# A change to a kernel

A Trainium2 kernel in raw Bass. Each change is traced through the code before it is run; then its result is given, and at the end why.

## The inputs

From the reference program:

~~~python
D_MODEL = 1024
BATCH = 1
SEQ = 512
DEPTH = 1
CHUNK = 64
EPS = 1e-6
ADA_PARTS = 6
M_HEADS = 4
M_HEAD_DIM = 256
M_WIDTH = M_HEADS * M_HEAD_DIM
CONV_WIDTH = 4
F_BIAS_LO = 3.0
F_BIAS_HI = 6.0
D_HEADS = 4
D_QK_DIM = 128
D_V_DIM = 2 * D_QK_DIM
D_QK_WIDTH = D_HEADS * 2 * D_QK_DIM
D_V_WIDTH = D_HEADS * D_V_DIM
Q_BLOCK = 128
IN_WIDTH = 2 * M_WIDTH + M_WIDTH + M_WIDTH + 2 * M_HEADS + 2 * D_QK_WIDTH + D_V_WIDTH + 2 * D_MODEL
P_HEADS = 8
N_KEYS = 128
N_EXPERTS = N_KEYS * N_KEYS
P_TOPK = 16
P_QUERY_DIM = 256
P_HALF = P_QUERY_DIM // 2
P_TOKEN_BLOCK = 128
kernel_name = "hybrid_mlstm_diffattn_peer_block"
_drawn_inputs = setup_inputs
def setup_inputs(seed: int = 0) -> dict:
    key = jax.random.key(seed)
    ks = jax.random.split(key, 26)
    f32 = jnp.float32
    def nrm(k, shape, scale):
        return jax.random.normal(k, shape, f32) * scale
    def gain(k, width):
        return 1.0 + nrm(k, (DEPTH, width), 0.05)
    f_bias = jnp.linspace(F_BIAS_LO, F_BIAS_HI, M_HEADS, dtype=f32)
    b_if = jnp.concatenate([nrm(ks[9], (DEPTH, M_HEADS), 0.1),
                            f_bias + nrm(ks[10], (DEPTH, M_HEADS), 0.1)], axis=-1)
    return {
        "x": nrm(ks[0], (BATCH, SEQ, D_MODEL), 1.0),
        "c": nrm(ks[1], (BATCH, D_MODEL), 1.0),
        "w_ada": nrm(ks[2], (DEPTH, D_MODEL, ADA_PARTS * D_MODEL), 0.5 * D_MODEL ** -0.5),
        "b_ada": nrm(ks[3], (DEPTH, ADA_PARTS * D_MODEL), 0.01),
        "g_pre_mix": gain(ks[4], D_MODEL),
        "g_post_mix": gain(ks[5], D_MODEL),
        "g_pre_ffn": gain(ks[6], D_MODEL),
        "g_post_ffn": gain(ks[7], D_MODEL),
        "w_in": nrm(ks[8], (DEPTH, D_MODEL, IN_WIDTH), D_MODEL ** -0.5),
        "b_if": b_if,
        "conv_w": nrm(ks[11], (DEPTH, CONV_WIDTH, 2 * M_WIDTH), CONV_WIDTH ** -0.5),
        "conv_b": nrm(ks[12], (DEPTH, 2 * M_WIDTH), 0.01),
        "m_head_gain": gain(ks[13], M_WIDTH),
        "lam_q1": nrm(ks[14], (DEPTH, D_QK_DIM), 0.1),
        "lam_k1": nrm(ks[15], (DEPTH, D_QK_DIM), 0.1),
        "lam_q2": nrm(ks[16], (DEPTH, D_QK_DIM), 0.1),
        "lam_k2": nrm(ks[17], (DEPTH, D_QK_DIM), 0.1),
        "d_head_gain": gain(ks[18], D_V_WIDTH),
        "w_br_m": nrm(ks[19], (DEPTH, M_WIDTH, D_MODEL), M_WIDTH ** -0.5),
        "w_br_d": nrm(ks[20], (DEPTH, D_V_WIDTH, D_MODEL), D_V_WIDTH ** -0.5),
        "w_out": nrm(ks[21], (DEPTH, D_MODEL, D_MODEL), D_MODEL ** -0.5),
        "w_query": nrm(ks[22], (DEPTH, D_MODEL, P_HEADS * P_QUERY_DIM), D_MODEL ** -0.5),
        "sub_keys": nrm(ks[23], (DEPTH, P_HEADS, 2, N_KEYS, P_HALF), P_HALF ** -0.5),
        "expert_u": nrm(ks[24], (DEPTH, N_EXPERTS, D_MODEL), D_MODEL ** -0.5),
        "expert_v": nrm(ks[25], (DEPTH, N_EXPERTS, D_MODEL), (P_HEADS * P_TOPK) ** -0.5),
    }
def setup_inputs(seed=0):
    import zlib
    import numpy as np
    out = dict(_drawn_inputs(seed))
    spreads = {}
    factors = {'g_post_ffn': 4.135, 'conv_b': 7.845}
    for name, (base, spread) in spreads.items():
        noise = np.random.default_rng([zlib.crc32(name.encode()), seed]).standard_normal(out[name].shape)
        drawn = base * np.exp(spread * noise) if base else spread * noise
        out[name] = jnp.asarray(drawn.astype(out[name].dtype))
    for name, factor in factors.items():
        out[name] = (out[name] * factor).astype(out[name].dtype)
    return out
~~~

## The kernel

This version passes the check below. Parts that the changes do not touch are left out, as marked.

~~~python
import math
from contextlib import ExitStack
import numpy as np
import concourse.bass as bass
from concourse import mybir
F32 = mybir.dt.float32
F32R = mybir.dt.float32r
U32 = mybir.dt.uint32
ALU = mybir.AluOpType
ACT = mybir.ActivationFunctionType
AX_X = mybir.AxisListType.X
P = 128
D = 1024
T = 512
KD = D // P
NT = T // P
EPS = 1e-6
HEADS = 4
DH = 256
# ... lines 20 to 22 left out
PH = 8
NK = 128
TOPK = 16
HALVES = 2
GC = 256
LAM_INIT = 0.8 - 0.6 * math.exp(-0.3 * 0)
NEG = -3.0e38
# ... lines 30 to 34 left out
def wait(eng, sem, value):
    if isinstance(value, int) and value <= 0:
        return
    eng.wait_ge(sem, value)
# ... lines 39 to 52 left out
class Alloc:
    sems = []
    def __init__(self, nc, tag):
        self.nc, self.tag, self.stack = nc, tag, ExitStack()
# ... lines 57 to 61 left out
    def sb(self, name, shape, dt=F32):
        return self.stack.enter_context(self.nc.sbuf_tensor(f"{self.tag}_{name}", shape, dt))
    def ps(self, name, shape, dt=F32):
        return self.stack.enter_context(self.nc.psum_tensor(f"{self.tag}_{name}", shape, dt))
    def sem(self, name):
        Alloc.sems.append(self.nc.alloc_semaphore(f"{self.tag}_{name}"))
        return Alloc.sems[-1]
# ... lines 69 to 73 left out
    Alloc.sems = []
def as_f32(ap):
    return ap.bitcast(F32)
# ... lines 77 to 94 left out
        raw = al.sb("raw", [P, groups, KD, GC])
# ... lines 96 to 104 left out
        ps = [al.ps(f"ps{i}", [P, T]) for i in range(4)]
# ... lines 106 to 108 left out
        landed = [al.sem(f"landed{i}") for i in range(groups)]
# ... lines 110 to 113 left out
        summed, meaned, powed, normed, turned, modded, hi_done, even_lo, odd_lo = map(
            al.sem, ("summed", "meaned", "powed", "normed", "turned", "modded", "hi_done", "even_lo", "odd_lo"))
        w = columns(A["w_ada"][0])
        block = al.block()
# ... lines 118 to 245 left out
    def __init__(self, al):
        self.raw = [al.sb(f"raw{i}", [P, KD, GC]) for i in range(2)]
        self.landed = [al.sem(f"landed{i}") for i in range(2)]
        self.loads = 0
# ... lines 250 to 252 left out
def project_block(nc, tag, slots, sections, make, ada=None, following=None, ahead=None):
    with Alloc(nc, tag) as al:
        raw, landed, base = slots.raw, slots.landed, 16 * slots.loads
        whi = [al.sb(f"whi{i}", [P, KD, GC], F32R) for i in range(2)]
        wlo = [al.sb(f"wlo{i}", [P, KD, GC], F32R) for i in range(2)]
        bank = [al.ps(f"bank{i}", [P, 512]) for i in range(4)]
        part_hi, part_lo = al.sem("part_hi"), al.sem("part_lo")
        w_hi, w_lo, units = al.sem("w_hi"), al.sem("w_lo"), al.sem("units")
        freed = [al.sem(f"freed{i}") for i in range(4)]
        al.freed = freed
# ... lines 263 to 270 left out
        for kind, groups, load, operand in sections:
# ... lines 272 to 275 left out
        parts = [slice(k, k + 2) for k in range(0, KD, 2)]
        block = al.block()
# ... lines 278 to 302 left out
        def _(pool):
            for kind, groups, load, operand, gb, ub, per in plan:
                for it in pairs(pool, groups // 2, gb == 0):
                    for s in range(2):
                        if isinstance(it, int) and gb + 2 * it + s == 0:
                            continue
                        pool.wait_ge(w_hi, gb + 2 * it + s + 1)
                        pool.tensor_tensor(wlo[s][:], raw[s][:], as_f32(whi[s][:]), ALU.subtract).then_inc(w_lo, 1)
# ... lines 311 to 389 left out
        def _(act):
            empty_scalar(act, view(act), units)
def w_group(w, col0, step=GC):
    v = columns(w)
    def load(sp, it, s):
        return v[:, :, bass.ds(settled(sp, col0 + it * 2 * GC + s * step), GC)]
    return load
# ... lines 397 to 439 left out
def mlstm_block(nc, con, qk, v, out_gate, gates, y_hi, y_lo):
    H = HEADS
# ... lines 442 to 467 left out
        block = al.block()
# ... lines 469 to 627 left out
    def load(sp, it, s):
        return branch[:, :, bass.ds(it * GC, GC)] if s else gates[:, :, bass.ds(gate_col + it * GC, GC)]
    return load
def gated_branch_block(nc, tag, slots, load, hT, y, merged, following, m_hl=None, ada=None):
# ... lines 632 to 662 left out
        def scalar(act, units_of, units):
            seen = {}
            for sec, it, s, c, u, bank, freed in units_of:
                if s:
                    continue
                act.wait_ge(units, u + 1)
                wait(act, freed_bank(2 + c), it)
                act.activation(sg[c][:], bank[:], ACT.Sigmoid).then_inc(freed, 1)
# ... lines 671 to 675 left out
        def vector(dve, units_of, units):
            for sec, it, s, c, u, bank, freed in units_of:
                if sec == 1:
                    dve.wait_ge(units, u + 1)
                    dve.tensor_copy(v[:, c, bass.ds(2 * it + s, 1), 0:DH],
                                    bank[:, 0:DH].rearrange("p (a d) -> p a d", a=1)).then_inc(freed, 1)
        def scalar(act, units_of, units):
            for sec, it, s, c, u, bank, freed in units_of:
                if sec == 0:
                    act.wait_ge(units, u + 1)
                    act.activation(qk[:, bass.ds(4 * it + 2 * s + c, 1), :],
                                   bank[:].rearrange("p (a t) -> p a t", a=1), ACT.Copy).then_inc(freed, 1)
# ... lines 688 to 711 left out
        block = al.block()
        @block.tensor
        def _(pe):
            def scores(n):
                h, j = steps[n]
                wait(pe, p_done, 2 * (n - 1))
                for c in range(2):
                    pe.matmul(ps_s[n % 2][c][:, 0:(j + 1) * P], qk[:, 2 * h + c, j * P:(j + 1) * P],
                              qk[:, 8 + 2 * h + c, 0:(j + 1) * P], start=True, stop=True).then_inc(s_done, 1)
# ... lines 721 to 772 left out
        def _(pool):
            for n in range(N):
                pool.wait_ge(ms_done, n + 1)
                wait(pool, y_done, n - 1)
                pool.tensor_tensor(rstd[n % 2][:], ms[n % 2][:], con.pow_half[:, 0:1], ALU.pow).then_inc(pow_done, 1)
# ... lines 778 to 829 left out
    def make(al):
        def vector(dve, units_of, units):
            for sec, it, s, c, u, bank, freed in units_of:
                if c % 2 == 0:
                    dve.wait_ge(units, u + 1)
                    dve.tensor_copy(y[:, c, bass.ds((2 * it + s) * GC, GC)], bank[:, 0:GC]).then_inc(freed, 1)
        def scalar(act, units_of, units):
            for sec, it, s, c, u, bank, freed in units_of:
                if c % 2:
                    act.wait_ge(units, u + 1)
                    act.activation(y[:, c, bass.ds((2 * it + s) * GC, GC)], bank[:, 0:GC], ACT.Copy).then_inc(freed, 1)
        return vector, scalar
    project_block(nc, "proj_o", slots, [("N", 4, w_group(A["w_out"][0], 0), lambda s: m_hl)], make)
def middle_block(nc, con, x_src, y, x1, hi, lo, slots, following):
    with Alloc(nc, "mid") as al:
# ... lines 845 to 852 left out
        ps = [al.ps(f"ps{i}", [P, P]) for i in range(2)]
# ... lines 854 to 861 left out
        block = al.block()
        @block.sync
        def _(sp):
            for t in range(NT):
                sp.dma_start(x[:, t], x_src[t * P:(t + 1) * P, :]).then_inc(x_in[t], 16)
            slots.load_ahead(sp, following)
            for t in range(NT):
                sp.wait_ge(sum_done, t + 1)
                sp.dma_start(x1[t * P:(t + 1) * P, :], x[:, t]).then_inc(stored, 16)
            sp.wait_ge(stored, 16 * NT)
# ... lines 872 to 898 left out
        def _(pool):
            for n in range(2):
                pool.wait_ge(ms_done, n + 1)
                pool.tensor_tensor(rstd[n][:], ms[n][:], con.pow_half[:, 0:NT], ALU.pow).then_inc(pow_done, 1)
            for k in range(1, KD, 2):
                pool.wait_ge(hi_done, k + 1)
                pool.tensor_tensor(lo[:, k], h[:, k % HBUF], as_f32(hi[:, k]), ALU.subtract).then_inc(odd_lo, 1)
        @block.tensor
        def _(pe):
# ... lines 908 to 915 left out
            for k in range(KD):
                wait(pe, modded, k - 3)
                for t in range(NT):
                    mm = pe.transpose(ps_h[k % 4][:, t * P:(t + 1) * P], xn[:, t, k * P:(k + 1) * P], con.ident[:])
# ... lines 920 to 925 left out
        def _(dve):
# ... lines 927 to 958 left out
class Consts:
    def __init__(self, al):
# ... lines 961 to 971 left out
def mixer(nc, con, slots, A, hT, x1):
    x = A["x"].rearrange("b s d -> (b s) d")
    with Alloc(nc, "mix") as al:
# ... lines 975 to 986 left out
        with Alloc(nc, "mhl") as am:
# ... lines 988 to 992 left out
            recycle_semaphores(nc, slots.landed)
            middle_block(nc, con, x, y, x1, *hT, slots, w_group(A["w_query"][0], 0))
class Ring:
    def __init__(self, al, slots):
        self.tile = [slots.raw[i // 2][:, (i % 2) * KD // 2:(i % 2 + 1) * KD // 2, :].rearrange("p k n -> p (k n)")
                     for i in range(U_RING)]
# ... lines 999 to 1061 stand in the diff
        self.acc = al.sb("acc", [P, D])
        self.idx = al.sb("idx", [P, SLOTS], U32)
        self.gate, self.dots, self.raw, self.coef = [al.sb(n, [P, SLOTS]) for n in ("gate0", "dots", "raw", "coef")]
        self.u_row_in, self.v_row_in = [[al.sem(f"{n}_row_in{i}") for i in range(ROWS)] for n in "uv"]
        self.idx_done, self.dot_done, self.raw_done, self.coef_done, self.acc_done = map(
            al.sem, ("idx_done", "dot_done", "raw_done", "coef_done", "acc_done"))
    def fetch(self, pool, r, u_table, v_table):
        at = bass.IndirectOffsetOnAxis(ap=self.idx[:, r:r + 1], axis=0)
# ... lines 1070 to 1080 left out
    def weigh(self, act, r):
# ... lines 1082 to 1084 left out
        act.activation(self.coef[:, r:r + 1], self.raw[:, r:r + 1], ACT.Copy,
                       scale=self.gate[:, r:r + 1]).then_inc(self.coef_done, 1)
    def add(self, dve, r):
        v = self.rows[:, r % ROWS, D:2 * D]
        dve.wait_ge(self.v_row_in[r % ROWS], 16 * (r // ROWS + 1))
        dve.wait_ge(self.coef_done, r + 1)
        if r == 0:
            dve.tensor_scalar(self.acc[:], v, self.coef[:, 0:1], None, ALU.mult).then_inc(self.acc_done, 1)
        else:
# ... lines 1094 to 1107 stand in the diff
    left, over = SLOTS - r, NEXP - 8
    for n in range(over):
        if (n + 1) * left // over > n * left // over:
            outside[n].append(r)
            r += 1
    assert r == SLOTS
    return inside, outside
IN_AT, OUT_AT = slots_of_steps()
RING = U_RING
def act_of(slot):
# ... lines 1118 to 1130 stand in the diff
            ap = spare[:, taken[0]:taken[0] + size]
            taken[0] += size
# ... lines 1133 to 1152 stand in the diff
             "hi_done", "lo_done", "u_done", "gelu_done", "chosen", "exp_done", "sub_done",
             "pool_step", "keys_done", "slots_t", "slots_done", "hot_done", "g_done", "staged", "sum_inv", "is_rank",
             "is_row"))
        vhi, vlo = [[al.sb(f"{n}{i}", [P, D], F32R) for i in range(RING)] for n in ("vhi", "vlo")]
        whi, wlo = [[al.sb(f"{n}{i}", [P, TD], F32R) for i in range(RING)] for n in ("whi", "wlo")]
        wt, yg = [al.sb(f"wt{i}", [P, TD]) for i in range(2)], [al.sb(f"yg{i}", [P, 512]) for i in range(4)]
# ... lines 1159 to 1164 left out
        (vhi_done, vlo_done, wt_done, whi_done, wlo_done, used, x_in, ss_done, chain_done, pow_done, yg_done, dve_sum,
         pool_sum, stored, ss0_done, ms0_done, pow0_done, y0_done, sum0_done) = map(al.sem, (
             "vhi_done", "vlo_done", "wt_done", "whi_done", "wlo_done", "used", "x_in", "ss_done", "chain_done",
             "pow_done", "yg_done", "dve_sum", "pool_sum", "stored", "ss0_done", "ms0_done", "pow0_done", "y0_done",
             "sum0_done"))
# ... lines 1170 to 1178 stand in the diff
                if n >= 4:
                    sp.wait_ge(lo_done, n - 3)
                    sp.dma_start(raw[n % U_RING], u[n * P:(n + 1) * P, :]).then_inc(landed[n % U_RING], 16)
                    sp.wait_ge(gelu_done, n - 3)
                    sp.dma_start(acts[(n - 4) * P:(n - 3) * P, :], act_t[n % 4][:]).then_inc(kept[n % 4], 16)
# ... lines 1184 to 1188 left out
            def flush(gi, h, piece):
                tok = gi * (G_STEPS * G_TOK) + h * 8 * G_TOK
                rows = slice(piece * NK // 4, (piece + 1) * NK // 4)
# ... lines 1192 to 1203 left out
            for n in range(NEXP, NEXP + 4):
                m, rows = n - NEXP, slice((n - NEXP) * P, (n - NEXP + 1) * P)
# ... lines 1206 to 1212 left out
            for n in range(RING, NEXP):
                s, rows = n % RING, slice(n * P, (n + 1) * P)
# ... lines 1215 to 1231 left out
        def _(pe):
            def every(n, s):
# ... lines 1234 to 1236 left out
                for k in range(KD):
                    for a, m in ((uhi, hT[0]), (uhi, hT[1]), (ulo, hT[0])):
                        mm = pe.matmul(ps_u[s % 2][:, 0:TD], a[s % 2][:, k, :], m[:, k, P:T], start=(i == 0),
                                       stop=(i == 3 * KD - 1))
                        i += 1
                mm.then_inc(u_done, 1)
            def turn_slots(tt):
# ... lines 1244 to 1250 stand in the diff
                m = G_STEPS * gi + q
                pe.wait_ge(hot_done, m + 1)
                for b in range(2):
                    wait(pe, staged, 2 * m + b - 1)
                    for k in range(4):
                        mm = pe.matmul(ps_g[b][:, k, :], hot_j[q % 2][:, 4 * b + k, :], hot_i[q % 2][:, 4 * b + k, :],
                                       start=True, stop=True)
# ... lines 1258 to 1265 stand in the diff
                for q in range(G_STEPS):
                    every(N_HOT0 + G_STEPS * gi + q, q)
                    gates(gi, q)
# ... lines 1269 to 1271 left out
            for it in pairs(pe, NEXP // RING, True, True):
                for s in range(RING):
# ... lines 1274 to 1277 left out
                    for t in range(ND):
                        ts = slice(t * P, (t + 1) * P)
                        for i, (w, m) in enumerate(((whi, vhi), (whi, vlo), (wlo, vhi))):
                            for h in range(2):
                                mm = pe.matmul(out[t][h][:], w[s][:, ts], m[s][:, h * 512:(h + 1) * 512],
# ... lines 1283 to 1285 left out
        def _(act):
# ... lines 1287 to 1290 left out
            def every(n):
# ... lines 1292 to 1298 left out
                act.activation(act_t[n % 4][:], ps_u[n % 2][:, 0:TD], ACT.Gelu).then_inc(gelu_done, 1)
            def gates(gi, q):
                m = G_STEPS * gi + q
                for b in range(2):
# ... lines 1303 to 1305 left out
                    t0 = (q % 8) * G_TOK + 4 * b
                    act.activation(stage[q // 8][:, :, t0:t0 + 4], ps_g[b].rearrange("p t i -> p i t"),
                                   ACT.Copy).then_inc(staged, 1)
# ... lines 1309 to 1316 stand in the diff
            act.wait_ge(flushed[0], 64 * (N_HOT // G_STEPS))
            act.wait_ge(flushed[1], 64 * (N_HOT // G_STEPS))
            for n in range(NEXP):
# ... lines 1320 to 1322 left out
                act.activation(vhi[s][:], v[s], ACT.Copy).then_inc(vhi_done, 1)
                act.wait_ge(wt_done, n + 1)
                act.activation(whi[s][:], wt[n % 2][:], ACT.Copy).then_inc(whi_done, 1)
# ... lines 1326 to 1337 left out
        def _(pool):
# ... lines 1339 to 1342 left out
            def pick_keys(tt):
                if tt == 1:
                    pool.wait_ge(got.idx_done, 1)
                else:
                    wait(pool, slots_t, tt - 1)
# ... lines 1348 to 1354 stand in the diff
                        pool.wait_ge(pool_step, step[0])
                        chain(pool.tensor_tensor(pick[c][:, :, 0:w], pick[c][:, :, 0:w], pick[c][:, :, w:2 * w],
                                                 ALU.add))
                    pool.wait_ge(pool_step, step[0])
                    pool.tensor_tensor(flat(key[c]).unsqueeze(2), pick[c][:, :, 0:1], pick[c][:, :, 1:2],
                                       ALU.add).then_inc(keys_done, 1)
            pick_keys(0)
            pool.wait_ge(got.idx_done, 1)
# ... lines 1363 to 1378 left out
        def _(dve):
# ... lines 1380 to 1382 left out
            def at(tt, k):
                dve.wait_ge(chosen, STAGES * tt + k)
            def top8(out, src, tt, k, count):
                for x in range(count):
                    op = dve.max(out=out(x), in_=src(x))
                op.then_inc(chosen, 1)
                at(tt, k)
            def where(out, vals, src, tt, k, count):
                for x in range(count):
                    op = dve.max_index(out=out(x), in_max=vals(x), in_values=src(x))
                op.then_inc(chosen, 1)
                at(tt, k)
            def strike(out, vals, src, tt, k, count):
                for x in range(count):
                    op = dve.match_replace(out=out(x), in_to_replace=vals(x), in_values=src(x), imm_value=NEG)
# ... lines 1398 to 1463 stand in the diff
                    op = dve.tensor_copy(slot[i][:, (tt - 1) * P:tt * P], ps_g[0][:, i, :])
                op.then_inc(slots_done, 1)
            def gates(m):
                wait(dve, g_done, 2 * (m - 1))
                shape = [P, G_TOK, NK]
                keys = con.iota[:].unsqueeze(1).to_broadcast(shape)
                i_s, j_s, g_s = [slot[x][:, m * G_TOK:(m + 1) * G_TOK].unsqueeze(2).to_broadcast(shape) for x in range(3)]
                dve.tensor_tensor(hot_i[m % 2][:], keys, i_s, ALU.is_equal).then_inc(is_row, 1)
# ... lines 1472 to 1475 left out
            for n in range(NEXP):
                if n == N_HOT0:
                    copy_slots(NT - 1)
                    dve.wait_ge(slots_done, ND)
                if N_HOT0 <= n < N_HOT0 + N_HOT:
# ... lines 1481 to 1488 stand in the diff
                    for r in IN_AT[n]:
                        got.dot(dve, r, con.h0[:])
            dve.wait_ge(flushed[1], 64 * (N_HOT // G_STEPS))
            for n in range(NEXP):
# ... lines 1493 to 1497 left out
                dve.tensor_tensor(vlo[s][:], v[s], as_f32(vhi[s][:]), ALU.subtract).then_inc(vlo_done, 1)
# ... lines 1499 to 1522 left out
            for m in range(2 * ND):
                t, half = m // 2, slice(m % 2 * 512, (m % 2 + 1) * 512)
                if m % 2:
                    wait(dve, pool_sum, t - 1)
                dve.scalar_tensor_tensor(out=yg[m % 4][:], in0=out[t][m % 2][:], scalar=rstd[:, t:t + 1],
                                         in1=con.row_b[:, half], op0=ALU.mult, op1=ALU.mult).then_inc(yg_done, 1)
                if m % 2 == 0:
                    dve.wait_ge(yg_done, m + 1)
                    dve.tensor_tensor(x[:, t + 1, half], x[:, t + 1, half], yg[m % 4][:], ALU.add).then_inc(dve_sum, 1)
def experts(nc, con, slots, ring, A, hT, x1, acts, gmat, out):
    with Alloc(nc, "experts") as al:
        hot = [al.sb(f"hot{i}", [P, G_TOK, NK]) for i in range(4)]
# ... lines 1535 to 1554 stand in the diff
    acts = nc.dram_tensor("act_scratch", (NK * NK, TD), F32, kind="Internal").ap()
    gmat = nc.dram_tensor("gate_scratch", (NK * NK, TD), F32, kind="Internal").ap()
    with Alloc(nc, "con") as al:
        con = Consts(al)
        hT = al.sb("h_hi", [P, KD, T], F32R), al.sb("h_lo", [P, KD, T], F32R)
        slots = Slots(al)
        head_block(nc, con, slots, A, A["x"].rearrange("b s d -> (b s) d"), *hT)
        mixer(nc, con, slots, A, hT, x1)
        ring = Ring(al, slots)
# ... lines 1564 to 1567 left out
def kernel(**inputs):
# ... lines 1569 to 1579 left out
    rows = np.ascontiguousarray(np.asarray(inputs["expert_u"])[0])
# ... lines 1581 to 1587 left out
~~~

## The check

Each version is built for the chip and then run in the instruction-level simulator with its race detector on. The run must end, and the outputs must be finite and agree with the reference within bounds. A version can fail by a data race, a semaphore race, a deadlock, NaN or inf, wrong values, a read of memory that it has not written, or a refusal by the build. The simulator fills memory that was never written with NaN and refuses most reads of bytes that still belong to an earlier tile. The race detector takes semaphore waits and drains, with what follows from them, as order. Queue order serves between TensorE's matmuls and transposes, except in the row-tile case below; on another engine it does not order a compute instruction's write after an earlier compute instruction's read, whatever the distance. It also counts as data races, when nothing orders them, two engines on one PSUM bank and 32-partition quadrant, reads included; two matmuls from different row tiles of one tiling mode into one bank and quadrant; and two Pool instructions in which different Q7 cores both read or both write the same 16 partitions, the cores being counted from each operand's start partition. A wait on an engine's compute instruction covers its earlier compute instructions. Most reads of SBUF or PSUM bytes last written under another tensor's name are refused, padding included.

## Change 1, to the kernel above

~~~diff
--- before.py
+++ after.py
@@ -999,63 +999,166 @@
         self.u_in, self.v_in, self.ag_in = [[al.sem(f"{n}{i}") for i in range(U_RING)] for n in ("u_in", "v_in", "ag_in")]
     def load_u(self, sp, A, s, n):
         sp.dma_start(self.tile[s], A["expert_u"][bass.ds(n * P, P), :]).then_inc(self.u_in[s], 16)
-U_RING, R_STEPS, G_STEPS, G_TOK = 4, 12, 16, 8
+U_RING, R_STEPS, G_STEPS, G_TOK = 4, 8, 16, 8
 TD = T - P
 ND = TD // P
 SLOTS = PH * TOPK
 ROWS = 4
 NEXP = NK
-def query_block(nc, slots, ring, A, hT, qry, keys, keys_in):
-    def ahead(sp):
-        for i in range(2):
-            half = A["sub_keys"][0][i * PH // 2:(i + 1) * PH // 2]
-            sp.dma_start(keys[i][:], half.rearrange("h c n d -> n (h c) d")).then_inc(keys_in, 16)
-        for s in range(U_RING):
-            ring.load_u(sp, A, s, s)
-    def make(al):
-        def vector(dve, units_of, units):
-            for sec, it, s, c, u, bank, freed in units_of:
-                pass
-        def scalar(act, units_of, units):
-            for sec, it, s, c, u, bank, freed in units_of:
-                act.wait_ge(units, u + 1)
-                act.activation(qry[:, bass.ds(4 * it + 2 * s + c, 1), :],
-                               bank[:].rearrange("p (a t) -> p a t", a=1), ACT.Copy).then_inc(freed, 1)
-        return vector, scalar
-    project_block(nc, "query", slots, [("T", 8, w_group(A["w_query"][0], 0), lambda s: hT)], make, ahead=ahead)
-def scores_block(nc, con, qry, keys, keys_in, sc):
-    HC = PH * HALVES
-    with Alloc(nc, "scores") as al:
+class Routing:
+    def __init__(self, ai, store):
+        flat = store.rearrange("p a b -> p (a b)")
+        self.taken = 0
+        def part(shape, dt=F32):
+            size = shape[0] * shape[1]
+            ap = flat[:, self.taken:self.taken + size]
+            self.taken += size
+            if dt != F32:
+                ap = ap.bitcast(dt)
+            return ap.rearrange("p (a b) -> p a b", b=shape[1])
+        self.top = [part([HC, TOPK]) for t in range(NT)]
+        self.ix = [part([HC, TOPK], U32) for t in range(NT)]
+        self.sc = [part([NT * HALVES, NK]) for i in range(2)]
+        self.struck = part([NT * HALVES, NK])
+        self.kept, self.found, self.searched = map(ai.sem, ("kept", "found", "searched"))
+    def search(self, dve, h, piece):
+        sc, struck, lo8, hi8 = self.sc[h % 2], self.struck, slice(0, 8), slice(8, 16)
+        each = [(x, self.top[x // HALVES][:, HALVES * h + x % HALVES, :], self.ix[x // HALVES][:, HALVES * h + x % HALVES, :])
+                for x in range(NT * HALVES)]
+        if piece == 0:
+            dve.wait_ge(self.kept, 2 * h + 2)
+            for x, top, ix in each:
+                op = dve.max(out=top[:, lo8], in_=sc[:, x, :])
+            op.then_inc(self.found, 1)
+        elif piece == 1:
+            dve.wait_ge(self.found, 4 * h + 1)
+            for x, top, ix in each:
+                op = dve.max_index(out=ix[:, lo8], in_max=top[:, lo8], in_values=sc[:, x, :])
+            op.then_inc(self.found, 1)
+        elif piece == 2:
+            dve.wait_ge(self.found, 4 * h + 2)
+            for x, top, ix in each:
+                op = dve.match_replace(out=struck[:, x, :], in_to_replace=top[:, lo8], in_values=sc[:, x, :],
+                                       imm_value=NEG)
+            op.then_inc(self.found, 1)
+        else:
+            dve.wait_ge(self.found, 4 * h + 3)
+            for x, top, ix in each:
+                op = dve.max(out=top[:, hi8], in_=struck[:, x, :])
+            op.then_inc(self.found, 1)
+            dve.wait_ge(self.found, 4 * h + 4)
+            for x, top, ix in each:
+                op = dve.max_index(out=ix[:, hi8], in_max=top[:, hi8], in_values=struck[:, x, :])
+            op.then_inc(self.searched, 1)
+HC = PH * HALVES
+PIECES, LATE_HEADS = 4, 2
+def query_block(nc, con, slots, ring, A, hT, qry, keys, rt):
+    with Alloc(nc, "query") as al:
+        raw, landed, base = slots.raw, slots.landed, 16 * slots.loads
+        slots.loads += PH // 2
+        whi, wlo = [[al.sb(f"{n}{i}", [P, KD, GC], F32R) for i in range(2)] for n in ("whi", "wlo")]
         keys_t = al.sb("keys_t", [P, HC, NK])
-        ps = [al.ps(f"ps{i}", [P, 4, P]) for i in range(4)]
-        turned, kept, scored, copied = map(al.sem, ("turned", "kept", "scored", "copied"))
+        bank = [al.ps(f"bank{i}", [P, T]) for i in range(4)]
+        ps = [al.ps(f"ps{i}", [P, 4, NK]) for i in range(4)]
+        freed = [al.sem(f"freed{i}") for i in range(4)]
+        keys_in, part_hi, part_lo, w_hi, w_lo, units, turned, keys_kept, scored = map(al.sem, (
+            "keys_in", "part_hi", "part_lo", "w_hi", "w_lo", "units", "turned", "keys_kept", "scored"))
+        load = w_group(A["w_query"][0], 0)
+        parts = [slice(k, k + 2) for k in range(0, KD, 2)]
         block = al.block()
+        @block.sync
+        def _(sp):
+            for i in range(2):
+                half = A["sub_keys"][0][i * PH // 2:(i + 1) * PH // 2]
+                sp.dma_start(keys[i][:], half.rearrange("h c n d -> n (h c) d")).then_inc(keys_in, 16)
+            for g in range(2, PH):
+                sp.wait_ge(w_lo, g - 1)
+                sp.dma_start(raw[g % 2][:], load(sp, g // 2, g % 2)).then_inc(landed[g % 2], 16)
+            for m in range(U_RING):
+                sp.wait_ge(w_lo, PH - 1 + m // 2)
+                ring.load_u(sp, A, m, m)
+        @block.gpsimd
+        def _(pool):
+            for g in range(1, PH):
+                pool.wait_ge(w_hi, g)
+                pool.tensor_tensor(wlo[g % 2][:], raw[g % 2][:], as_f32(whi[g % 2][:]), ALU.subtract).then_inc(w_lo, 1)
         @block.tensor
         def _(pe):
+            def group(g):
+                s = g % 2
+                if g > 0:
+                    pe.wait_ge(w_lo, g + 1)
+                for c in range(2):
+                    b = (2 * g + c) % 4
+                    wait(pe, freed[b], g // 2)
+                    cs, i = slice(c * P, (c + 1) * P), 0
+                    for k in range(KD):
+                        if g == 0 and c == 0 and k % 2 == 0:
+                            if k < KD - 2:
+                                pe.wait_ge(part_lo, k // 2 + 1)
+                            else:
+                                pe.wait_ge(w_lo, 1)
+                        for a, m in ((whi, hT[0]), (whi, hT[1]), (wlo, hT[0])):
+                            mm = pe.matmul(bank[b][:], a[s][:, k, cs], m[:, k, :], start=(i == 0), stop=(i == 3 * KD - 1))
+                            i += 1
+                    mm.then_inc(units, 1)
+            def scores(h):
+                for c in range(HALVES):
+                    pe.wait_ge(freed[(2 * h + c) % 4], h // 2 + 1)
+                for q in range(2):
+                    wait(pe, rt.kept, 2 * (h - 2) + q + 1)
+                    for x in range(4):
+                        t, c = 2 * q + x // 2, x % 2
+                        mm = pe.matmul(ps[2 * (h % 2) + q][:, x, :], qry[:, 2 * h + c, t * P:(t + 1) * P],
+                                       keys_t[:, 2 * h + c, :], start=True, stop=True)
+                    mm.then_inc(scored, 1)
+            group(0)
             pe.wait_ge(keys_in, 32)
             for q in range(4):
                 for m in range(4):
                     mm = pe.transpose(ps[q][:, m, :], keys[q // 2][:, 4 * (q % 2) + m, :], con.ident[:])
                 mm.then_inc(turned, 1)
-            for t in range(NT):
-                for q in range(4):
-                    pe.wait_ge(kept, 4)
-                    wait(pe, copied, 4 * (t - 1) + q + 1)
-                    for m in range(4):
-                        mm = pe.matmul(ps[q][:, m, :], qry[:, 4 * q + m, t * P:(t + 1) * P], keys_t[:, 4 * q + m, :],
-                                       start=True, stop=True)
-                    mm.then_inc(scored, 1)
+            for g in range(1, PH):
+                group(g)
+                if g == 1:
+                    pe.wait_ge(keys_kept, 4)
+                scores(g - 1)
+            scores(PH - 1)
+        @block.scalar
+        def _(act):
+            act.wait_ge(landed[0], base + 16)
+            for n, part in enumerate(parts):
+                act.activation(whi[0][:, part], raw[0][:, part], ACT.Copy).then_inc(part_hi, 1)
+            def keep_scores(h):
+                for q in range(2):
+                    act.wait_ge(scored, 2 * h + q + 1)
+                    wait(act, rt.searched, h - 1)
+                    act.activation(rt.sc[h % 2][:, 4 * q:4 * q + 4, :], ps[2 * (h % 2) + q][:],
+                                   ACT.Copy).then_inc(rt.kept, 1)
+            for g in range(PH):
+                if g + 1 < PH:
+                    act.wait_ge(landed[(g + 1) % 2], base + 16 * ((g + 1) // 2 + 1))
+                    wait(act, units, 2 * g)
+                    act.activation(whi[(g + 1) % 2][:], raw[(g + 1) % 2][:], ACT.Copy).then_inc(w_hi, 1)
+                for c in range(2):
+                    b = (2 * g + c) % 4
+                    act.wait_ge(units, 2 * g + c + 1)
+                    act.activation(qry[:, 2 * g + c, :], bank[b][:], ACT.Copy).then_inc(freed[b], 1)
+                if g > 0:
+                    keep_scores(g - 1)
+            keep_scores(PH - 1)
         @block.vector
         def _(dve):
+            for n, part in enumerate(parts):
+                dve.wait_ge(part_hi, n + 1)
+                dve.tensor_tensor(wlo[0][:, part], raw[0][:, part], as_f32(whi[0][:, part]),
+                                  ALU.subtract).then_inc(part_lo if n < len(parts) - 1 else w_lo, 1)
             for q in range(4):
                 dve.wait_ge(turned, q + 1)
-                dve.tensor_copy(keys_t[:, 4 * q:4 * q + 4, :], ps[q][:]).then_inc(kept, 1)
-        @block.scalar
-        def _(act):
-            for t in range(NT):
-                for q in range(4):
-                    act.wait_ge(scored, 4 * t + q + 1)
-                    act.activation(sc[t][:, 4 * q:4 * q + 4, :], ps[q][:], ACT.Copy).then_inc(copied, 1)
+                dve.tensor_copy(keys_t[:, 4 * q:4 * q + 4, :], ps[q][:]).then_inc(keys_kept, 1)
+            for h in range(PH - LATE_HEADS):
+                for piece in range(PIECES):
+                    rt.search(dve, h, piece)
 class Gathered:
     def __init__(self, al):
         self.rows = al.sb("rows", [P, ROWS, 2 * D])
@@ -1094,14 +1197,18 @@
             dve.wait_ge(self.acc_done, r)
             dve.scalar_tensor_tensor(out=self.acc[:], in0=v, scalar=self.coef[:, r:r + 1], in1=self.acc[:],
                                      op0=ALU.mult, op1=ALU.add).then_inc(self.acc_done, 1)
-N_ROUTE, N_MID, N_HOT = NT * R_STEPS, 4, TD // G_TOK
+PAIR_BLOCKS = (0, 0, 1, 16), (16, 1, 4, 8), (40, 4, 8, 4), (56, 8, 16, 1)
+PAIRS = 64
+N_SEARCH = LATE_HEADS * PIECES
+N_ROUTE = N_SEARCH + NT * R_STEPS
+N_MID, N_HOT = 4, TD // G_TOK
 N_HOT0 = N_ROUTE + N_MID
 N_TAIL = NEXP - N_HOT0 - N_HOT
 def slots_of_steps():
     inside = [[] for n in range(NEXP)]
     r = 0
     for n in range(N_ROUTE, NEXP):
-        if n < N_HOT0 or n >= N_HOT0 + N_HOT or n % 2 == 0:
+        if n < N_HOT0 or (n < N_HOT0 + N_HOT and n % 2 == 0) or (n >= N_HOT0 + N_HOT and n % 4 != 3):
             inside[n].append(r)
             r += 1
     outside = [[] for n in range(NEXP)]
@@ -1118,13 +1225,12 @@
     return slot[:, 0:ND, :].rearrange("p a n -> p (a n)")
 def g_of(slot):
     return slot[:, ND:2 * ND, :].rearrange("p a n -> p (a n)")
-def experts_block(nc, con, ring, hot, stage, early, got, A, hT, sc, acts, gmat, x1, dst):
-    HC = PH * HALVES
+def experts_block(nc, con, ring, hot, stage, early, got, rt, A, hT, acts, gmat, x1, dst):
     u = A["expert_u"]
     with Alloc(nc, "xin") as al:
         raw, landed = ring.tile, ring.u_in
         cut_of = [x.rearrange("p (k n) -> p k n", k=KD) for x in raw]
-        uhi, ulo, act_t, slot, gsum, ginv, gate = early
+        uhi, ulo, act_t, slot, gsum, ginv = early
         spare, taken = stage[1][:].rearrange("p a b -> p (a b)"), [0]
         def part(shape, dt=F32):
             size = shape[0] * shape[1]
@@ -1133,20 +1239,19 @@
             if dt != F32:
                 ap = ap.bitcast(dt)
             return ap.rearrange("p (a b) -> p a b", b=shape[1])
-        sc2 = part([HC, NK])
+        cand, cand2 = part([PH, PAIRS]), part([PH, PAIRS])
         pick = [part([SLOTS, TOPK]) for c in range(2)]
-        top, ix, ixf = part([HC, TOPK]), part([HC, TOPK], U32), part([HC, TOPK])
-        best, bpos, au, bu = part([PH, TOPK]), part([PH, TOPK], U32), part([PH, TOPK], U32), part([PH, TOPK], U32)
-        rank = [part([PH, TOPK]) for c in range(2)]
-        key = [part([PH, TOPK]) for c in range(2)]
-        eg, ge, gate = part([PH, TOPK]), part([PH, TOPK]), gate[:]
+        ixf = [part([HC, TOPK]) for i in range(2)]
+        best, bpos, eg, ge = part([PH, TOPK]), part([PH, TOPK], U32), part([PH, TOPK]), part([PH, TOPK])
+        shifted = [part([PH, TOPK], U32) for i in range(3)]
+        rank, key, gate = [[part([PH, TOPK]) for c in range(2)] for n in range(3)]
         gate0 = got.gate[:].rearrange("p (h k) -> p h k", h=PH)
         flat = lambda ap: ap.rearrange("p h k -> p (h k)")
         hot_j, hot_i = hot[0:2], hot[2:4]
         ps_u = [al.ps(f"ps_u{i}", [P, 512]) for i in range(2)]
         out = [[al.ps(f"out{t}{h}", [P, 512]) for h in range(2)] for t in range(ND)]
         ps_g = [out[ND - 1][b][:].rearrange("p (k n) -> p k n", n=NK) for b in range(2)]
-        kept = [al.sem(f"kept{i}") for i in range(4)]
+        kept, ranked = [al.sem(f"kept{i}") for i in range(4)], al.sem("ranked")
         flushed = [al.sem(f"flushed{i}") for i in range(2)]
         (hi_done, lo_done, u_done, gelu_done, chosen, exp_done, sub_done, pool_step, keys_done,
          slots_t, slots_done, hot_done, g_done, staged, sum_inv, is_rank, is_row) = map(al.sem, (
@@ -1170,9 +1275,7 @@
         END = NEXP - 7
         block = al.block()
         assert N_TAIL > 0 and N_TAIL % 4 == 0
-        cand = [sc[t].rearrange("p (h c) k -> p h (c k)", c=2) for t in range(NT)]
-        cand2 = sc2.rearrange("p (h c) k -> p h (c k)", c=2)
-        STAGES = 16
+        STAGES, RANKS = 10, 9
         @block.sync
         def _(sp):
             def every(n):
@@ -1244,7 +1347,7 @@
                 pe.wait_ge(keys_done, 2 * tt + 2)
                 pe.wait_ge(chosen, STAGES * (tt + 1))
                 wait(pe, slots_done, tt - 1)
-                for i, src in enumerate((key[0], key[1], gate)):
+                for i, src in enumerate((key[0], key[1], gate[tt % 2])):
                     mm = pe.transpose(ps_g[0][:, i, :], flat(src), con.ident[:])
                 mm.then_inc(slots_t, 1)
             def gates(gi, q):
@@ -1258,8 +1361,8 @@
                     mm.then_inc(g_done, 1)
             for n in range(N_HOT0):
                 every(n, n)
-                if n in (2 * R_STEPS + 6, 3 * R_STEPS + 6):
-                    turn_slots(n // R_STEPS - 1)
+                if n in (N_SEARCH + 2 * R_STEPS + 5, N_SEARCH + 3 * R_STEPS + 5):
+                    turn_slots((n - N_SEARCH) // R_STEPS - 1)
             turn_slots(NT - 1)
             pe.wait_ge(slots_done, ND)
             for gi in pairs(pe, N_HOT // G_STEPS, True):
@@ -1309,8 +1412,8 @@
             cut(0)
             for n in range(NEXP):
                 every(n)
-                if n < N_ROUTE and n % R_STEPS == R_STEPS - 1:
-                    act.wait_ge(sub_done, n // R_STEPS + 1)
+                if N_SEARCH <= n < N_ROUTE and (n - N_SEARCH) % R_STEPS == 3:
+                    act.wait_ge(sub_done, (n - N_SEARCH) // R_STEPS + 1)
                     act.activation(ge, eg, ACT.Exp).then_inc(exp_done, 1)
                 if N_HOT0 <= n < N_HOT0 + N_HOT:
                     gates((n - N_HOT0) // G_STEPS, (n - N_HOT0) % G_STEPS)
@@ -1348,7 +1451,7 @@
                 for c in range(HALVES):
                     pool.wait_ge(is_rank, 2 * tt + c + 1)
                     p4 = pick[c].rearrange("p (h k) a -> p h k a", h=PH)
-                    nums = ixf.rearrange("p (h c) k -> p h c k", c=2)[:, :, c, :].unsqueeze(2).to_broadcast(
+                    nums = ixf[tt % 2].rearrange("p (h c) k -> p h c k", c=2)[:, :, c, :].unsqueeze(2).to_broadcast(
                         [P, PH, TOPK, TOPK])
                     chain(pool.tensor_tensor(p4, p4, nums, ALU.mult))
                     for w in (8, 4, 2):
@@ -1398,66 +1501,85 @@
                 op.then_inc(chosen, 1)
                 at(tt, k)
             lo8, hi8 = slice(0, 8), slice(8, 16)
+            c_of, c2_of = (lambda x: cand[:, x, :]), (lambda x: cand2[:, x, :])
             def route(tt, s):
-                s_of, s2_of = (lambda x: sc[tt][:, x, :]), (lambda x: sc2[:, x, :])
-                c_of, c2_of = (lambda x: cand[tt][:, x, :]), (lambda x: cand2[:, x, :])
                 if s == 0:
+                    wait(dve, keys_done, 2 * (tt - 1))
+                    if tt == 0:
+                        dve.wait_ge(rt.searched, PH)
+                    dve.tensor_copy(ixf[tt % 2], rt.ix[tt]).then_inc(chosen, 1)
+                    t4 = rt.top[tt].rearrange("p (h c) k -> p h c k", c=2)
+                    for at0, a0, a1, b1 in PAIR_BLOCKS:
+                        shape = [P, PH, a1 - a0, b1]
+                        op = dve.tensor_tensor(
+                            cand[:, :, at0:at0 + (a1 - a0) * b1].rearrange("p h (a b) -> p h a b", b=b1),
+                            t4[:, :, 0, a0:a1].unsqueeze(3).to_broadcast(shape),
+                            t4[:, :, 1, 0:b1].unsqueeze(2).to_broadcast(shape), ALU.add)
+                    op.then_inc(chosen, 1)
+                    at(tt, 2)
+                    top8(lambda x: best[:, x, lo8], c_of, tt, 3, PH)
+                elif s == 1:
+                    where(lambda x: bpos[:, x, lo8], lambda x: best[:, x, lo8], c_of, tt, 4, PH)
+                elif s == 2:
+                    strike(c2_of, lambda x: best[:, x, lo8], c_of, tt, 5, PH)
+                elif s == 3:
+                    top8(lambda x: best[:, x, hi8], c2_of, tt, 6, PH)
                     wait(dve, exp_done, tt)
-                    dve.memset(gsum[:], 0.0)
-                    top8(lambda x: top[:, x, lo8], s_of, tt, 1, HC)
-                elif s == 1:
-                    where(lambda x: ix[:, x, lo8], lambda x: top[:, x, lo8], s_of, tt, 2, HC)
-                elif s == 2:
-                    strike(s2_of, lambda x: top[:, x, lo8], s_of, tt, 3, HC)
-                elif s == 3:
-                    top8(lambda x: top[:, x, hi8], s2_of, tt, 4, HC)
+                    dve.tensor_tensor(eg, best, best[:, :, 0:1].to_broadcast([P, PH, TOPK]),
+                                      ALU.subtract).then_inc(sub_done, 1)
                 elif s == 4:
-                    where(lambda x: ix[:, x, hi8], lambda x: top[:, x, hi8], s2_of, tt, 5, HC)
+                    where(lambda x: bpos[:, x, hi8], lambda x: best[:, x, hi8], c2_of, tt, 7, PH)
+                    dve.wait_ge(exp_done, tt + 1)
+                    dve.tensor_reduce(gsum[:], ge, AX_X, ALU.add).then_inc(chosen, 1)
+                    at(tt, 8)
+                    dve.reciprocal(ginv[:], gsum[:]).then_inc(sum_inv, 1)
+                    dve.wait_ge(sum_inv, tt + 1)
+                    dve.tensor_tensor(gate0 if tt == 0 else gate[tt % 2], ge,
+                                      ginv[:].unsqueeze(2).to_broadcast([P, PH, TOPK]), ALU.mult).then_inc(chosen, 1)
                 elif s == 5:
-                    wait(dve, keys_done, 2 * tt)
-                    dve.tensor_copy(ixf, ix).then_inc(chosen, 1)
-                    at(tt, 6)
-                    t4 = top.rearrange("p (h c) k -> p h c k", c=2)
-                    shape = [P, PH, TOPK, TOPK]
-                    dve.tensor_tensor(cand[tt].rearrange("p h (a b) -> p h a b", b=TOPK),
-                                      t4[:, :, 0, :].unsqueeze(3).to_broadcast(shape),
-                                      t4[:, :, 1, :].unsqueeze(2).to_broadcast(shape), ALU.add).then_inc(chosen, 1)
-                    at(tt, 7)
-                elif s == 6:
                     if tt == 1:
+                        dve.wait_ge(keys_done, 2)
                         dve.scalar_tensor_tensor(out=got.idx[:], in0=flat(key[0]), scalar=float(NK), in1=flat(key[1]),
                                                  op0=ALU.mult, op1=ALU.add).then_inc(got.idx_done, 1)
+                    pair_ranks(tt)
+                else:
+                    if s == 6:
+                        wait(dve, keys_done, 2 * tt)
+                        at(tt, 10)
                     elif tt > 1:
                         copy_slots(tt - 1)
-                    top8(lambda x: best[:, x, lo8], c_of, tt, 8, PH)
-                elif s == 7:
-                    where(lambda x: bpos[:, x, lo8], lambda x: best[:, x, lo8], c_of, tt, 9, PH)
-                elif s == 8:
-                    strike(c2_of, lambda x: best[:, x, lo8], c_of, tt, 10, PH)
-                elif s == 9:
-                    top8(lambda x: best[:, x, hi8], c2_of, tt, 11, PH)
-                elif s == 10:
-                    where(lambda x: bpos[:, x, hi8], lambda x: best[:, x, hi8], c2_of, tt, 12, PH)
-                    dve.tensor_single_scalar(au, bpos, 4, ALU.logical_shift_right)
-                    dve.tensor_single_scalar(bu, bpos, 15, ALU.bitwise_and).then_inc(chosen, 1)
-                    at(tt, 13)
-                    dve.tensor_copy(rank[0], au)
-                    dve.tensor_copy(rank[1], bu).then_inc(chosen, 1)
-                else:
                     opts = con.iota[:, 0:TOPK].unsqueeze(1).to_broadcast([P, SLOTS, TOPK])
-                    dve.tensor_tensor(eg, best, best[:, :, 0:1].to_broadcast([P, PH, TOPK]),
-                                      ALU.subtract).then_inc(sub_done, 1)
-                    at(tt, 14)
-                    for c in range(HALVES):
-                        mine = flat(rank[c]).unsqueeze(2).to_broadcast([P, SLOTS, TOPK])
-                        dve.tensor_tensor(pick[c], mine, opts, ALU.is_equal).then_inc(is_rank, 1)
-                    dve.wait_ge(exp_done, tt + 1)
-                    dve.tensor_reduce(gsum[:], ge, AX_X, ALU.add).then_inc(chosen, 1)
-                    at(tt, 15)
-                    dve.reciprocal(ginv[:], gsum[:]).then_inc(sum_inv, 1)
-                    dve.wait_ge(sum_inv, tt + 1)
-                    dve.tensor_tensor(gate0 if tt == 0 else gate, ge,
-                                      ginv[:].unsqueeze(2).to_broadcast([P, PH, TOPK]), ALU.mult).then_inc(chosen, 1)
+                    mine = flat(rank[s - 6]).unsqueeze(2).to_broadcast([P, SLOTS, TOPK])
+                    dve.tensor_tensor(pick[s - 6], mine, opts, ALU.is_equal).then_inc(is_rank, 1)
+            def pair_ranks(tt):
+                def done(k):
+                    dve.wait_ge(ranked, RANKS * tt + k)
+                for n, bits in enumerate((4, 3, 2)):
+                    op = dve.tensor_single_scalar(shifted[n], bpos, bits, ALU.logical_shift_right)
+                op.then_inc(ranked, 1)
+                done(1)
+                dve.scalar_tensor_tensor(out=rank[0], in0=shifted[1], scalar=-1.0, in1=shifted[0], op0=ALU.add,
+                                         op1=ALU.max).then_inc(ranked, 1)
+                done(2)
+                dve.scalar_tensor_tensor(out=rank[0], in0=shifted[2], scalar=-6.0, in1=rank[0], op0=ALU.add,
+                                         op1=ALU.max).then_inc(ranked, 1)
+                done(3)
+                dve.scalar_tensor_tensor(out=rank[0], in0=bpos, scalar=-48.0, in1=rank[0], op0=ALU.add,
+                                         op1=ALU.max).then_inc(ranked, 1)
+                done(4)
+                dve.tensor_scalar(rank[1], rank[0], 1.0, 8.0, ALU.add, ALU.mult).then_inc(ranked, 1)
+                dve.tensor_scalar(eg, rank[0], 6.0, None, ALU.add).then_inc(ranked, 1)
+                done(6)
+                dve.scalar_tensor_tensor(out=rank[1], in0=rank[0], scalar=16.0, in1=rank[1], op0=ALU.mult,
+                                         op1=ALU.min).then_inc(ranked, 1)
+                done(7)
+                dve.scalar_tensor_tensor(out=rank[1], in0=eg, scalar=4.0, in1=rank[1], op0=ALU.mult,
+                                         op1=ALU.min).then_inc(ranked, 1)
+                done(8)
+                dve.scalar_tensor_tensor(out=rank[1], in0=rank[0], scalar=48.0, in1=rank[1], op0=ALU.add,
+                                         op1=ALU.min).then_inc(ranked, 1)
+                done(9)
+                dve.tensor_tensor(rank[1], bpos, rank[1], ALU.subtract).then_inc(chosen, 1)
             def copy_slots(tt):
                 dve.wait_ge(slots_t, tt)
                 for i in range(3):
@@ -1481,8 +1603,10 @@
                     gates(n - N_HOT0)
                 if n < NEXP - 1:
                     cut(n + 1)
-                if n < N_ROUTE:
-                    route(n // R_STEPS, n % R_STEPS)
+                if n < N_SEARCH:
+                    rt.search(dve, PH - LATE_HEADS + n // PIECES, n % PIECES)
+                elif n < N_ROUTE:
+                    route((n - N_SEARCH) // R_STEPS, (n - N_SEARCH) % R_STEPS)
                 else:
                     for r in IN_AT[n - 1]:
                         got.add(dve, r)
@@ -1535,20 +1659,15 @@
         got = Gathered(al)
         with Alloc(nc, "in") as ai:
             stage = [ai.sb("stage0", [P, NK, 8 * G_TOK])]
-            HC = PH * HALVES
-            sc = [stage[0][:].rearrange("p a b -> p (a b)")[:, t * HC * NK:(t + 1) * HC * NK].rearrange(
-                "p (a n) -> p a n", n=NK) for t in range(NT)]
-            with Alloc(nc, "qry") as aq:
-                qry = got.rows[:].rearrange("p a n -> p (a n)").rearrange("p (c t) -> p c t", t=T)
-                keys, keys_in = hot[0:2], aq.sem("keys_in")
-                query_block(nc, slots, ring, A, hT, qry, keys, keys_in)
-                scores_block(nc, con, qry, keys, keys_in, sc)
+            rt = Routing(al, stage[0][:])
+            qry = got.rows[:].rearrange("p a n -> p (a n)").rearrange("p (c t) -> p c t", t=T)
+            query_block(nc, con, slots, ring, A, hT, qry, hot[0:2], rt)
             stage.append(ai.sb("stage1", [P, NK, 8 * G_TOK]))
             uhi, ulo = [[ai.sb(f"{n}{i}", [P, KD, P], F32R) for i in range(2)] for n in ("uhi", "ulo")]
             act_t, slot = [[ai.sb(f"{n}{i}", [P, TD]) for i in range(c)] for n, c in (("act", 4), ("slot", 3))]
-            gsum, ginv, gate = ai.sb("gsum", [P, PH]), ai.sb("ginv", [P, PH]), ai.sb("gate", [P, PH, TOPK])
-            early = uhi, ulo, act_t, slot, gsum, ginv, gate
-        experts_block(nc, con, ring, hot, stage, early, got, A, hT, sc, acts, gmat, x1, out)
+            gsum, ginv = ai.sb("gsum", [P, PH]), ai.sb("ginv", [P, PH])
+            early = uhi, ulo, act_t, slot, gsum, ginv
+        experts_block(nc, con, ring, hot, stage, early, got, rt, A, hT, acts, gmat, x1, out)
 def build_program(nc, A, out):
     Alloc.sems = []
     x1 = nc.dram_tensor("x1_scratch", (T, D), F32, kind="Internal").ap()
~~~

### Trace

1. Hunks in order.
 - R_STEPS 12→8. `Routing` lays top, ix, sc, struck in stage0, with semaphores kept, found, searched.
 - `query_block` is rewritten and fused with the scores: whi, wlo, keys_t, 4 `bank` and 4 `ps` PSUM tensors, semaphores part_hi, part_lo, w_hi, w_lo, units, turned, keys_kept, scored, freed[4].
 - PAIR_BLOCKS, N_SEARCH, N_ROUTE and `slots_of_steps` change.
 - stage1 parts: cand, two ixf, shifted, gate[2]. STAGES is 10, RANKS 9.
 - PE `turn_slots` steps, ACT Exp step, Pool's ixf index, DVE `route` and `pair_ranks`, the search call, and the wiring in `experts`.

2. Spaces. stage0 holds 8192 floats: top 1024, ix 1024, sc 2048, struck 1024, total 5120. stage1: cand 1024, pick 4096, ixf 512, best to ge 512, shifted 384, rank/key/gate 768, total 7296. Query PSUM is 4+4 banks of 2 KiB, and the experts block also takes 8. Query SBUF beside stage0 is 32+8 = 40 KiB, below the 58 KiB of stage1 and its companions that replace it. All fit.

3. Are the 64 pairs enough, and are ranks decoded correctly? A pair in the top 16 needs (a+1)(b+1) ≤ 16. The blocks give a=0: 16 b's; a=1..3: 8; a=4..7: 4; a=8..15: 1. That covers them.
 - rank0 = max(p>>4, (p>>3)-1, (p>>2)-6, p-48). p=15: max(0,0,-3,-33)=0. p=39: max(2,3,3,-9)=3. p=40: 4. p=55: max(3,5,7,7)=7. p=63: max(3,6,9,15)=15.
 - Base = min(8(a+1), 16a, 4(a+6), a+48): a=0→0, 1→16, 3→32, 4→40, 7→52, 8→56, 9→57. These equal the block starts.
 - The mixed U32/F32 operands are small integers, exact in the fp32 ALU. The arithmetic holds.

4. Counts in `route`: ixf 1, cand 2, top8 3, where 4, strike 5, top8 6, where 7, reduce 8, gate 9, last subtract 10 = STAGES. `ranked` counts the shifts 1, then 2, 3, 4, 5, 6, 7, 8, 9 = RANKS. Each in-place operation follows a `done` of its source. eg is reused after `exp_done` ≥ tt+1, so Exp has read it. tensor_reduce overwrites gsum, so dropping its memset loses nothing.

5. Cross-engine reuse.
 - ixf[tt%2] at tt=2 waits keys_done ≥ 2, when Pool has finished tt=0. pick at s=6 waits keys_done 2·tt.
 - gate[1] is rewritten at n=36. PE read it in turn_slots(1) after every(29), and DVE waited slots_t ≥ 1 in copy_slots(1) at n=31. Ordered.
 - Deadlock? PE at n=29 needs keys_done 4, from DVE steps 22 and 23. DVE at 31 needs slots_t 1. PE at 37 needs keys_done 6, from DVE 30 and 31 and Pool after slots_t 1. No cycle.

6. Slots: N_ROUTE=40, N_HOT0=44, N_HOT=48, N_TAIL=36, divisible by 4. Inside slots are 4+24+27=55, leaving 73 over 120 steps, at most one each. The assertion holds.

7. `search`: found gains 4 per head, and the waits 4h+1..4h+4 match. sc[h%2] is rewritten after searched ≥ h-1, so head h-2 is finished. struck is rewritten by head h+1 after waits on found that cover the previous max_index. For late heads, keep_scores(7) needs searched 6, and DVE has searched heads 0..5 in the query block. `route` waits searched ≥ 8.

8. Query banks: group g uses banks (2g+c)%4 after freed ≥ g//2. scores(h) waits freed ≥ h//2+1 and kept for its ps slot. The key transposes' ps are released by keys_kept 4 before scores(0). These agree.

9. Query weights, w_hi: ACT increments part_hi four times for group 0, then w_hi once per group 1..7. Pool's `pool.wait_ge(w_hi, g)` therefore matches group g. The rewrite of whi[(g+1)%2] waits units 2g, so group g-1 is finished. Fine.

10. Query weights, w_lo: who increments it? DVE's fourth part does so through `then_inc(part_lo if n < len(parts) - 1 else w_lo, 1)` for group 0. Pool does so for groups 1..7. Could Pool's first increment come before DVE's? Pool g=1 waits only `w_hi` ≥ 1. ACT raises that after `landed[1]` and `wait(act, units, 2 * g)`, which with g=0 is no wait. ACT has issued group 0's parts by then, but has waited for nothing from DVE. DVE's fourth subtract waits part_hi 4 and has no successor that Pool or ACT waits on before Pool's g=1. The two increments are thus unordered.

11. Who waits at the value that either can supply? PE in group 0, c=0, k=6: `pe.wait_ge(w_lo, 1)`, then matmuls reading wlo[0][:, 6:8]. SP at g=2: `sp.wait_ge(w_lo, g - 1)`, that is ≥ 1, then a DMA over raw[0], whose parts 6..7 DVE may still be reading. If Pool's group 1 finished first, both waits would pass with DVE's last part outstanding. By time, DVE's 512-element part should precede a 2048-element ACT copy followed by a Pool subtract, so the simulated values are likely right. Nothing in the code enforces that order. The Trainium skill's big-picture page says engines run in parallel and synchronize only through semaphores, so a likely duration is not an order.

12. Does a later wait share the fault? w_lo ≥ 2 needs both first increments. From then on Pool alone counts, so SP's 7 and 8 for the ring loads are exact. For the ≥ 1 waits, part_lo covers parts 0..2 only; part 3 has no semaphore of its own. The suspicion of step 10 stays open.

13. Weighing. The pair decoding, buffers, banks and routing counts close. The remaining fault is w_lo, raised by DVE for group 0 and by Pool for group 1 with no order between them, while PE and SP wait for 1. A wait that either increment can meet is a semaphore race, present whichever finishes first, so it ranks above any wrong value on an unlucky schedule. The forecast is a semaphore race in the query block. The doubt is whether the detector counts this pair when the timing is favourable.

Verdict before the run: it fails with a semaphore race (chance of passing: 30 in 100).

### Result

The version failed with a semaphore race.

~~~text
SemaphoreRace: Pool (I-5783) increments semaphore 158:query_w_lo from 1 to 2 and is not ordered after SP (I-5761)'s wait for it >= 1, which can be met by DVE (I-6427) (incremented it to 1) and also by this update: on hardware the wait may pass after either.
~~~

## Trying a fix

Steps 10 and 11 found it: I-5783 is Pool's group 1 subtract, I-6427 DVE's fourth part, I-5761 SP's `sp.wait_ge(w_lo, g - 1)` at g=2. A repair can order Pool's update after DVE's. A Pool wait on `w_lo` does so, and serves PE's wait for 1 too.

~~~diff
--- before.py
+++ after.py
@@ -1082,4 +1082,5 @@
             for g in range(1, PH):
                 pool.wait_ge(w_hi, g)
+                pool.wait_ge(w_lo, g)
                 pool.tensor_tensor(wlo[g % 2][:], raw[g % 2][:], as_f32(whi[g % 2][:]), ALU.subtract).then_inc(w_lo, 1)
         @block.tensor
~~~

At g=1 only DVE can meet Pool's wait, so every Pool update follows the increment counted by PE's and SP's waits for 1. For later g Pool's own previous update supplies the count. DVE's last part needs only ACT's `part_hi`, so no cycle appears. Counts and space stay unchanged. The risk is a second fault in the long routing rewrite that this early stop hid; the traced counts make that less likely than a pass. Chance of passing: 77 in 100.

The patched version passed the check.

The run bears out that with Pool's wait in place neither the reported race nor another one remains; PE's wait for 1 was never named by a message, and the patched version was not run on a chip. The patch cures the fault. It gives up the overlap of Pool's group 1 subtract with DVE's last part; for later g Pool waits only for its own earlier update. ACT could instead wait for `w_lo` 1 before it raises `w_hi` for group 1.

## Why change 1 failed

For a wait for at least a count, an increment that it did not count and that could meet it in place of a counted one is safe only when ordered after the wait or after the increments that it counted. The message states the first half, the passing run bears out the second: Pool's update now follows the counted one.

Before the change the query ran through `project_block`. There, too, Pool skips the first group and waits for `w_hi`, one count higher; what raised `w_lo` for that group is left out, so its protection cannot be read.

A chip could be harmed: the big-picture page says engines run in parallel and synchronize only through semaphores. Were Pool first, SP's DMA could overwrite `raw[0]` while DVE reads it, and PE could read `wlo[0][:, 6:8]` unwritten. That schedule was not run.

The trace in hindsight. The forecast was right. Steps 10 and 11 decided it, and the passing run agrees: the patched version differs only in the order between the two sources. The first run also shows DVE arriving first, as step 11 expected of the simulated timing. That settles step 13's doubt: the detector counts the pair even when the timing is favourable.

Step 12 is false at 2. If Pool's first increment passes PE's and SP's waits for 1, PE can finish group 0, ACT can split group 2 after `units` 2, and Pool's g=2 raises `w_lo` to 2 without DVE's fourth part. Pool's third increment does need DVE, because ACT's `keep_scores(0)` stands before it and needs `keys_kept` 4, so SP's 7 and 8 are exact as step 12 says. The verdict did not rest on that sentence.

Recounted and found right: 55 slots inside and 73 outside, 7296 floats in stage1, 5120 in stage0, STAGES 10, RANKS 9.

To carry over. When more than one engine raises one counting semaphore, check for each wait whether another engine's increment could also reach its value, and whether something orders that increment after the wait or after the increments that the wait counted.
